# A change to a kernel

A Trainium2 kernel in Tile. Each change is traced through the code before it is run; then its result is given, and at the end why.

## The inputs

From the reference program:

~~~python
D_MODEL = 1024
BATCH = 1
SEQ = 256
DEPTH = 2
RET_HEADS = 4
RET_QK_DIM = D_MODEL // RET_HEADS
RET_V_DIM = 2 * RET_QK_DIM
RET_QK_TOTAL = RET_HEADS * RET_QK_DIM
RET_V_TOTAL = RET_HEADS * RET_V_DIM
RET_IN_COLS = 2 * RET_QK_TOTAL + 2 * RET_V_TOTAL
RET_CHUNK = 128
ROPE_BASE = 10000.0
CONV_WIDTH = 3
D_FF = 7 * D_MODEL // 2
N_EXPERTS = 8
TOP_K = 2
NORM_EPS = 1e-6
kernel_name = "hybrid_retention_shortconv_moe"
_drawn_inputs = setup_inputs
def setup_inputs(seed: int = 0) -> dict:
    key = jax.random.key(seed)
    ks = jax.random.split(key, 24)
    def w(k, shape, fan_in):
        return jax.random.normal(k, shape, jnp.float32) * (fan_in ** -0.5)
    def gain(k):
        return 1.0 + 0.02 * jax.random.normal(k, (D_MODEL,), jnp.float32)
    return {
        "x": jax.random.normal(ks[0], (BATCH, SEQ, D_MODEL), jnp.float32),
        "norm_mix0": gain(ks[1]),
        "ret_w_in": w(ks[2], (D_MODEL, RET_IN_COLS), D_MODEL),
        "ret_w_out": w(ks[3], (RET_V_TOTAL, D_MODEL), RET_V_TOTAL),
        "norm_ffn0": gain(ks[4]),
        "ffn_w_gate": w(ks[5], (D_MODEL, D_FF), D_MODEL),
        "ffn_w_up": w(ks[6], (D_MODEL, D_FF), D_MODEL),
        "ffn_w_down": w(ks[7], (D_FF, D_MODEL), D_FF),
        "norm_mix1": gain(ks[8]),
        "conv_w_in": w(ks[9], (D_MODEL, 3 * D_MODEL), D_MODEL),
        "conv_w": w(ks[10], (CONV_WIDTH, D_MODEL), CONV_WIDTH),
        "conv_w_out": w(ks[11], (D_MODEL, D_MODEL), D_MODEL),
        "norm_ffn1": gain(ks[12]),
        "moe_router": w(ks[13], (D_MODEL, N_EXPERTS), D_MODEL),
        "moe_w_gate": w(ks[14], (N_EXPERTS, D_MODEL, D_FF), D_MODEL),
        "moe_w_up": w(ks[15], (N_EXPERTS, D_MODEL, D_FF), D_MODEL),
        "moe_w_down": w(ks[16], (N_EXPERTS, D_FF, D_MODEL), D_FF),
        "norm_final": gain(ks[17]),
    }
def setup_inputs(seed=0):
    import zlib
    import numpy as np
    out = dict(_drawn_inputs(seed))
    spreads = {}
    factors = {}
    for name, (base, spread) in spreads.items():
        noise = np.random.default_rng([zlib.crc32(name.encode()), seed]).standard_normal(out[name].shape)
        drawn = base * np.exp(spread * noise) if base else spread * noise
        out[name] = __import__('jax').numpy.asarray(drawn.astype(out[name].dtype))
    for name, factor in factors.items():
        out[name] = (out[name] * factor).astype(out[name].dtype)
    return out
~~~

## The kernel

This version passes the check below. Parts that the changes do not touch are left out, as marked.

~~~python
from contextlib import ExitStack
import numpy as np
import concourse.bass as bass
import concourse.tile as tile
from concourse import mybir
F32 = mybir.dt.float32
F32R = mybir.dt.float32r
I32 = mybir.dt.int32
BF16 = mybir.dt.bfloat16
AF = mybir.ActivationFunctionType
OP = mybir.AluOpType
AX = mybir.AxisListType
P = 128
S = 256
D = 1024
NE = 8
NU = 14
EPS = 1e-6
N_DENSE = 90
N_MOE = 3 * NU * NE
NPC = N_DENSE + N_MOE
C_ID, C_COS, C_SIN, C_MASK = 0, 128, 384, 640
C_IOTA, C_LT, C_ONES, C_TRI, C_E = 2176, 2304, 2432, 2560, 2624
C_ALL = 2640
R_BUFS = 14
H_BUFS = 4
L_BUFS = 4
LA = 2
WARM = 6
WARM0 = 8
WARM2 = 3
COUNT_AT = 10
MU = 7
CAP = 96
NG = CAP // 32
def consumption_order():
    order = list(range(N_DENSE))
    for s in range(MU * NE):
        order += [N_DENSE + 6 * s + i for i in range(4)]
        if s:
            order += [N_DENSE + 6 * s - 2, N_DENSE + 6 * s - 1]
    return order + [NPC - 2, NPC - 1]
class Trunk:
    def __init__(self, ctx, tc, w, x, gT, gfin, convw, router, cst, eoh, out):
        self.ctx, self.tc, self.nc = ctx, tc, tc.nc
        self.w, self.x, self.convw, self.gfin = w, x, convw, gfin
        self.router, self.cst, self.eoh, self.out, self.gT_dram = router, cst, eoh, out, gT
        self.order = consumption_order()
        pool = lambda name, bufs, **k: ctx.enter_context(tc.tile_pool(name=name, bufs=bufs, **k))
        self.rawp = pool("raw", R_BUFS)
        self.com = pool("common", 1)
        self.sm = pool("small", 4)
        self.dense = ExitStack()
        pool = lambda name, bufs, **k: self.dense.enter_context(tc.tile_pool(name=name, bufs=bufs, **k))
        self.hp = pool("wh", H_BUFS, side="right")
        self.lp = pool("wl", L_BUFS, side="right")
        self.accp = pool("acc", 4, space=bass.MemoryType.PSUM)
        self.psp = pool("ps", 4, space=bass.MemoryType.PSUM)
        self.raw, self.W = {}, {}
# ... lines 60 to 62 left out
    def moe_pools(self):
        self.dense.close()
        pool = lambda name, **k: self.ctx.enter_context(self.tc.tile_pool(name=name, reuse_waits="tile", **k))
        self.xp = pool("x", bufs=1, side="right")
        self.gup = pool("gu", bufs=4, space=bass.MemoryType.PSUM)
        self.accp = pool("macc", bufs=2, space=bass.MemoryType.PSUM)
        self.psp = pool("mps", bufs=2, space=bass.MemoryType.PSUM)
    def ps(self):
        return self.psp.tile([P, 512], F32, name="ps")
    def bank(self):
        return self.accp.tile([P, 512], F32, name="acc")
    def banks(self):
        return [[self.bank(), self.bank()] for _ in range(2)]
    def dma_next(self, t=None):
        j = self.n_dma
        if j >= NPC:
            return
        if t is None:
            t = self.rawp.tile([P, 2048], F32, name="raw")
        else:
            self.extra.add(j)
        cuts = [slice(0, 2048)]
        if j < 2:
            cuts = [slice(0, 1024), slice(1024, 2048)]
        elif j == NPC - 1:
            cuts = [slice(0, 1024), slice(1024, 2048)]
        for f in cuts:
            self.nc.sync.dma_start(t[:, f], self.w[self.order[j]][:, f])
        self.raw[j] = t
        self.n_dma += 1
    def split_next(self, later=None):
        n = self.n_split
        j, half = divmod(n, 2)
        self.W[n] = h, l = self.hp.tile([P, 1024], F32R, name="wh"), self.lp.tile([P, 1024], F32R, name="wl")
        self.n_split += 1
        r = self.raw[j][:, half * 1024:(half + 1) * 1024]
        self.nc.scalar.activation(h, r, AF.Copy)
        def rest(eng):
            eng.tensor_tensor(l, r, h.bitcast(F32), op=OP.subtract)
            if half:
                self.dma_next()
# ... lines 104 to 107 left out
    def ahead(self, n):
        while self.n_split <= min(n, self.limit):
            self.split_next()
    def get(self, piece, half, nk):
        n = 2 * piece + half
        self.ahead(n + self.la)
        return [t.rearrange("p (k c) -> p k c", k=nk) for t in self.W[n]]
    def mm(self, out, lhsT, rhs, start, stop):
        self.nc.tensor.matmul(out, lhsT, rhs, start=start, stop=stop)
    def split(self, h, l, src, scale=None):
        nc = self.nc
        if scale is None:
            nc.scalar.activation(h, src, AF.Copy)
            nc.vector.tensor_tensor(l, src, h.bitcast(F32), op=OP.subtract)
        else:
            nc.scalar.activation(h, src, AF.Copy, scale=scale)
            nc.vector.scalar_tensor_tensor(l, src, scale, h.bitcast(F32), op0=OP.mult, op1=OP.subtract)
    def splits(self, parts):
        nc = self.nc
        for h, l, src, scale in parts:
            nc.scalar.activation(h, src, AF.Copy, scale=scale)
        for h, l, src, scale in parts:
            nc.vector.scalar_tensor_tensor(l, src, scale, h.bitcast(F32), op0=OP.mult, op1=OP.subtract)
    def setup(self):
        nc = self.nc
        self.h = self.com.tile([P, 2, D], F32, name="h")
        self.ident = self.com.tile([P, 128], F32, name="ident")
        self.gT = self.com.tile([P, 4, 8], F32, name="gT")
        self.mhalf = self.com.tile([P, 1], F32, name="mhalf")
        nc.vector.memset(self.mhalf, -0.5)
        self.junk = self.com.tile([P, 512], BF16, name="junk")
        self.zero = self.com.tile([P, 512], BF16, name="zero")
# ... lines 140 to 143 left out
        for tb in range(2):
# ... lines 145 to 152 left out
    def warm(self, n):
        p = self.ps()
        for _ in range(n):
            self.nc.tensor.matmul(p, self.zero[:, 0:P], self.zero, start=True, stop=True)
    def late_setup(self):
        nc = self.nc
        self.cm = self.com.tile([P, C_ALL - C_IOTA], F32, name="cm")
        self.gR = self.com.tile([P, 8, 8], F32, name="gR")
        nc.scalar.dma_start(self.cm, self.cst[:, C_IOTA:C_ALL])
        nc.scalar.dma_start(self.gR, self.router)
    def new_xT(self):
        return [self.com.tile([P, 8, 256], F32R, name="xT", bufs=3) for _ in range(2)]
    def powr(self, out, src):
        self.nc.gpsimd.tensor_tensor(out, src, self.mhalf, op=OP.pow)
    def stats(self, tb):
        nc = self.nc
        ss = self.sm.tile([P, 4], F32, name="ss")
        for hf in range(2):
            nc.scalar.activation(self.junk, self.h[:, tb, hf * 512:(hf + 1) * 512], AF.Square,
                                 accum_out=ss[:, hf:hf + 1])
        return self.rstd(ss)
    def rstd(self, ss):
        nc = self.nc
        nc.vector.tensor_tensor(ss[:, 2:3], ss[:, 0:1], ss[:, 1:2], op=OP.add)
        nc.vector.tensor_scalar(ss[:, 2:3], ss[:, 2:3], 1.0 / D, EPS, op0=OP.mult, op1=OP.add)
        r = self.sm.tile([P, 1], F32, name="rs")
        self.powr(r, ss[:, 2:3])
        return r
    def to_T(self, n, xT, gi):
        nc = self.nc
        tb, q = divmod(n, 2)
        p = self.ps().rearrange("p (k t) -> p k t", k=4)
        for k in range(4):
            kb = 4 * q + k
            nc.tensor.transpose(p[:, k], self.h[:, tb, kb * P:(kb + 1) * P], self.ident)
        t = slice(tb * P, (tb + 1) * P)
        return lambda: self.splits([(xT[0][:, 4 * q + k, t], xT[1][:, 4 * q + k, t], p[:, k],
                                     self.gT[:, gi, 4 * q + k:4 * q + k + 1]) for k in range(4)])
    def add(self, n, accs):
        tb, hf = divmod(n, 2)
        hs = self.h[:, tb, hf * 512:(hf + 1) * 512]
        self.nc.vector.tensor_tensor(hs, hs, accs[tb][hf], op=OP.add)
    def stationary_w(self, piece, xT, early=False):
        o = self.ps().rearrange("p (j t) -> p j t", j=2)
        for j in range(2):
            W = self.get(piece, j, 8)
# ... lines 199 to 207 left out
    def gate_up(self, piece, x, ntb, mid=None, steps=None, first=2):
        o = [self.ps() for _ in range(ntb)]
        def part(half, tb):
            WH, WL = self.get(piece + half // 2, half % 2, 2)
            for k in range(2):
                kb = 2 * half + k
                self.mm(o[tb], x(0, kb, tb), WH[:, k], kb == 0, False)
                self.mm(o[tb], x(1, kb, tb), WH[:, k], False, False)
            for k in range(2):
                kb = 2 * half + k
                self.mm(o[tb], x(0, kb, tb), WL[:, k], False, kb == 7)
# ... lines 219 to 232 left out
    ALL = ((0, 0), (0, 1), (1, 0), (1, 1))
    def rows(self, piece, y, accs, units, first, last, mid=None):
        for k in range(2):
            if k and mid is not None:
                mid()
            WH, WL = self.get(piece, k, 2)
            for tb, hf in units:
                self.mm(accs[tb][hf], y(0, k, tb), WH[:, hf], first and k == 0, False)
                self.mm(accs[tb][hf], y(1, k, tb), WH[:, hf], False, False)
            for tb, hf in units:
                self.mm(accs[tb][hf], y(0, k, tb), WL[:, hf], False, last and k == 1)
    def finish(self, piece, y, accs, trans, order=(0, 2, 1, 3), hold=1):
# ... lines 245 to 256 left out
    def swiglu(self, pool, o, rs):
        nc = self.nc
        hs = []
        for p, r in zip(o, rs):
            sg = pool.tile([P, 256], F32, name="sg", bufs=len(o))
            nc.scalar.activation(sg, p[:, 0:256], AF.Silu, scale=r)
            h = pool.tile([P, 256], F32, name="hid", bufs=len(o))
            nc.vector.scalar_tensor_tensor(h, p[:, 256:512], r, sg, op0=OP.mult, op1=OP.mult)
            hs.append(h)
        return hs
    def hid_T(self, pool, hs, out=None):
        nc = self.nc
        ntb = len(hs)
        p = self.ps()[:, 0:ntb * 256].rearrange("p (k t) -> p k t", k=2)
        for tb in range(ntb):
            for k in range(2):
                nc.tensor.transpose(p[:, k, tb * P:(tb + 1) * P], hs[tb][:, k * P:(k + 1) * P], self.ident)
        hH, hL = out or [pool.tile([P, 2, ntb * P], F32R, name=n, bufs=ntb) for n in ("hH", "hL")]
        self.split(hH, hL, p)
        return lambda a, k, tb: (hH, hL)[a][:, k, tb * P:(tb + 1) * P]
    def retention(self, base, rp, after):
        nc = self.nc
        xT = self.new_xT()
        cs = rp.tile([P, 2, 256], F32, name="cs")
        ev = [self.to_T(n, xT, 0) for n in range(2)]
        ev[0]()
        accs = self.banks()
# ... lines 284 to 286 left out
        def rotary(o, name):
            a = rp.tile([P, 2, 256], F32, name="tmp", bufs=2)
            b = rp.tile([P, 2, 256], F32, name="tmp", bufs=2)
            nc.vector.tensor_tensor(a, o, cos, op=OP.mult)
            nc.vector.tensor_tensor(b, o, sin, op=OP.mult)
            r = rp.tile([P, 2, 256], F32, name=name)
            nc.vector.tensor_tensor(r[:, 0], a[:, 0], b[:, 1], op=OP.subtract)
            nc.vector.tensor_tensor(r[:, 1], b[:, 0], a[:, 1], op=OP.add)
            return r
        def transpose_o(og):
            oT = self.com.tile([P, 2, 4, 256], F32R, name="xT", bufs=3)
            for tb in range(2):
                p = self.ps().rearrange("p (k t) -> p k t", k=4)
                for k in range(4):
                    nc.tensor.transpose(p[:, k], og[tb][:, k * P:(k + 1) * P], self.ident)
                f = (slice(None), slice(None), slice(tb * P, (tb + 1) * P))
                self.split(oT[:, 0][f], oT[:, 1][f], p)
            return [lambda a, k, tb, q=q: oT[:, a, 2 * q + k, tb * P:(tb + 1) * P] for q in range(2)]
        x = lambda a, kb, tb: xT[a][:, kb, tb * P:(tb + 1) * P]
        at = base
        prev = oT = None
        for hd in range(4):
            mask = rp.tile([P, 384], F32, name="mask")
            nc.scalar.dma_start(mask, self.cst[:, C_MASK + hd * 384:C_MASK + (hd + 1) * 384])
            if hd == 0:
                def step0():
                    self.to_T(2, xT, 0)()
                def step1():
                    ev[1]()
                def step3():
                    self.to_T(3, xT, 0)()
                    nc.scalar.dma_start(cs, self.cst[:, C_COS:C_COS + 512].rearrange("p (a t) -> p a t", a=2))
# ... lines 319 to 321 left out
                for r in rs:
                    r2 = self.sm.tile([P, 1], F32, name="r2")
# ... lines 324 to 333 left out
            vH = rp.tile([P, 2, 512], F32R, name="vH")
            vL = rp.tile([P, 2, 512], F32R, name="vL")
# ... lines 336 to 342 left out
            sH = rp.tile([P, 384], F32R, name="sH")
            sL = rp.tile([P, 384], F32R, name="sL")
            def scores():
                sp = self.ps()
                for d in range(2):
                    self.mm(sp[:, 0:256], kT[:, d, 0:P], qT[:, d], d == 0, d == 1)
                for d in range(2):
                    self.mm(sp[:, 256:384], kT[:, d, P:256], qT[:, d, P:256], d == 0, d == 1)
                sm = rp.tile([P, 384], F32, name="tmp", bufs=2)
                for tb, f in ((0, slice(0, 256)), (1, slice(256, 384))):
                    nc.vector.scalar_tensor_tensor(sm[:, f], sp[:, f], rs[tb], mask[:, f],
                                                   op0=OP.mult, op1=OP.mult)
                self.split(sH, sL, sm)
# ... lines 356 to 358 left out
            for tb in range(2):
                sg = rp.tile([P, 512], F32, name="tmp", bufs=2)
# ... lines 361 to 363 left out
            for tb in range(2):
# ... lines 365 to 371 left out
                ss = self.sm.tile([P, 4], F32, name="ss")
# ... lines 373 to 376 left out
                og = rp.tile([P, 512], F32, name="og", bufs=2)
# ... lines 378 to 388 left out
    def ffn(self, base, fp, xT, after, ev):
        x = lambda a, kb, tb: xT[a][:, kb, tb * P:(tb + 1) * P]
        ev()
        accs = self.banks()
        at = base
        hs = rs = None
        for u in range(NU):
            box = {}
            def mid():
                if hs is not None:
                    box["T"] = self.hid_T(fp, hs)
            if u == 0:
                rs = []
                def step1():
                    self.to_T(3, xT, 1)()
                    rs.append(self.stats(0))
# ... lines 405 to 410 left out
            if u:
                def last():
                    box["last"] = self.hid_T(fp, hs)
                self.rows(at, box["T"], accs, self.ALL, u == 1, False, last if u == NU - 1 else None)
                at += 1
        return self.finish(at, box["last"], accs, after, hold=2)
    def conv(self, base, vp, xT, after, ev):
        nc = self.nc
        wc = vp.tile([P, 8, 3], F32, name="wc")
        nc.scalar.dma_start(wc, self.convw)
        late = [self.to_T(n, xT, 2) for n in (1, 3)]
        for f in [ev] + late:
            f()
        accs = self.banks()
        u = vp.tile([P, 2, 258], F32, name="u")
        nc.vector.memset(u[:, :, 0:2], 0.0)
        c = u[:, :, 2:258]
        rows = vp.tile([P, 2, 256], F32, name="rows")
        r1 = rows[:, 0:1].to_broadcast([P, 2, 256])
        r2 = rows[:, 1:2].to_broadcast([P, 2, 256])
        at = base
        y = None
        parts = lambda yT, ys: self.split(yT[0], yT[1], ys)
        of = lambda yT: lambda a, k, tb: yT[a][:, k, tb * P:(tb + 1) * P]
        for cp in range(4):
# ... lines 436 to 451 left out
            ys = vp.tile([P, 2, 256], F32, name="ysb")
# ... lines 453 to 462 left out
            if cp == 3:
                last = self.com.tile([P, 2, 2, 256], F32R, name="xT", bufs=3)
# ... lines 465 to 469 left out
            y = [vp.tile([P, 2, 256], F32R, name=n) for n in ("yH", "yL")] if cp < 3 else last
        y = of(y)
        return self.finish(at, y, accs, after, (0, 1, 2, 3))
    def plain_T(self, n):
        nc = self.nc
        if n == 0:
            self.tT = self.com.tile([P, 8, 256], F32, name="xT", bufs=3)
        tb, q = divmod(n, 2)
# ... lines 478 to 482 left out
        def ev():
            nc.scalar.activation(self.tT[:, 4 * q:4 * q + 4, tb * P:(tb + 1) * P], p, AF.Copy)
            nc.scalar.activation(tH, h, AF.Copy)
            nc.gpsimd.tensor_tensor(tL, h, tH.bitcast(F32), op=OP.subtract)
            if n == 1:
                self.rs0 = self.stats(0)
        return ev
    def moe(self, base, ev, mp):
        nc, tc = self.nc, self.tc
        cm, gR, tT = self.cm, self.gR, self.tT
        iota, LT, ones = (cm[:, c - C_IOTA:c - C_IOTA + 128] for c in (C_IOTA, C_LT, C_ONES))
# ... lines 494 to 496 left out
        small = lambda name, shape: mp.tile([P] + shape, F32, name=name)
        lg, sel, off, pos, gts = (small(n, [2, 8]) for n in ("lg", "sel", "off", "pos", "gts"))
        rs = []
        pl = [self.bank() for _ in range(2)]
        def logits(tb, q):
            for kb in range(4 * q, 4 * q + 4):
                self.mm(pl[tb][:, 0:8], tT[:, kb, tb * P:(tb + 1) * P], gR[:, kb], kb == 0, kb == 7)
        def select(tb):
# ... lines 505 to 507 left out
            c1 = mp.tile([P, 8, 8], F32, name="c1")
            c2 = mp.tile([P, 8, 8], F32, name="c2")
            rank = mp.tile([P, 8], F32, name="rank")
# ... lines 511 to 517 left out
        def positions():
            self.mm(pp[:, 8:16], LT, sel[:, 1], False, True)
            nc.vector.tensor_scalar(off, sel, -1000.0, 1000.0, op0=OP.mult, op1=OP.add)
            nc.vector.tensor_tensor(pos, off, pp[:, 0:16].rearrange("p (a b) -> p a b", a=2), op=OP.add)
        def one_hot(pr, t):
            nc.vector.tensor_tensor(t, iota[:, None, None, :].to_broadcast([P, 2, 2, P]),
                                    pos[:, :, 2 * pr:2 * pr + 2, None].to_broadcast([P, 2, 2, P]), op=OP.is_equal)
        new_oneh = lambda: mp.tile([P, 2, 2, P], F32R, name="oneh")
        PS = {0: new_oneh()}
        mx = small("mx", [2])
        ex = small("ex", [2, 8])
        def gates1():
            for tb in range(2):
                nc.vector.tensor_scalar(lg[:, tb], lg[:, tb], rs[tb], None, op0=OP.mult)
            nc.vector.tensor_reduce(mx, lg, axis=AX.X, op=OP.max)
            nc.vector.tensor_tensor(ex, lg, mx[:, :, None].to_broadcast([P, 2, 8]), op=OP.subtract)
            nc.gpsimd.tensor_tensor(ex, ebase, ex, op=OP.pow)
        def gates2():
            nc.vector.tensor_tensor(ex, ex, sel, op=OP.mult)
            nc.vector.tensor_reduce(mx, ex, axis=AX.X, op=OP.add)
            nc.vector.reciprocal(mx, mx)
            nc.vector.tensor_tensor(gts, ex, mx[:, :, None].to_broadcast([P, 2, 8]), op=OP.mult)
        fl = small("fl", [2, 8])
        fr = small("fr", [1])
        def overflow1():
            nc.vector.tensor_scalar(fl, pos, CAP - 0.5, None, op0=OP.is_gt)
            nc.vector.tensor_tensor(fl, fl, sel, op=OP.mult)
            nc.vector.tensor_reduce(fr, fl, axis=AX.XY, op=OP.add)
        def overflow2():
            p = self.ps()
            self.mm(p[:, 0:1], ones, fr, True, True)
            self.ovf = mp.tile([P, 1], I32, name="ovf")
            return lambda: nc.vector.tensor_copy(self.ovf, p[:, 0:1])
        PT, XP, GS, RR = {}, {}, {}, {}
        def gather(pr, kb, which=(0, 1)):
            a, b = which[0], which[-1] + 1
            p = self.ps()
            o = p[:, 0:(b - a) * CAP].rearrange("p (e t) -> p e t", t=CAP)
            for tb in range(2):
                for src in (tH, tL):
                    self.mm(o, src[:, tb, kb * P:(kb + 1) * P], PS[pr][:, tb, a:b, 0:CAP],
                            tb == 0 and src is tH, tb == 1 and src is tL)
            if pr not in XP:
                XP[pr] = self.xp.tile([P, 8, 2, CAP], F32, name="X", bufs=2)
            nc.vector.scalar_tensor_tensor(XP[pr][:, kb, a:b], o, self.gT[:, 3, kb:kb + 1], RR[pr][:, a:b],
                                           op0=OP.mult, op1=OP.mult)
        def row_factors(pr):
            p = self.ps()
            o = p[:, 0:2 * CAP].rearrange("p (e t) -> p e t", t=CAP)
            for tb in range(2):
                self.mm(o, rs[tb].to_broadcast([P, P]), PS[pr].bitcast(F32)[:, tb, :, 0:CAP], tb == 0, tb == 1)
            RR[pr] = mp.tile([P, 2, CAP], F32, name="rrow", bufs=2)
            nc.vector.tensor_copy(RR[pr], o)
        def slots(pr):
            t = PS[pr].bitcast(F32)
            p = self.ps()
            for i in range(2):
                for tb in range(2):
                    nc.tensor.transpose(p[:, (2 * i + tb) * P:(2 * i + tb + 1) * P], t[:, tb, i], self.ident)
            PT[pr] = mp.tile([P, 2, 2, P], F32R, name="onehT")
            nc.scalar.activation(PT[pr].rearrange("p e b t -> p (e b t)"), p, AF.Copy)
        def slot_gates(pr):
            t = PS[pr].bitcast(F32)
            p = self.ps()
            for i in range(2):
                e = 2 * pr + i
                for tb in range(2):
                    self.mm(p[:, i:i + 1], t[:, tb, i], gts[:, tb, e:e + 1], tb == 0, tb == 1)
            GS[pr] = mp.tile([P, 2], F32, name="gs", bufs=2)
            nc.vector.tensor_copy(GS[pr], p[:, 0:2])
        Y = {}
        def scale_y(e, accs):
            g = GS[e // 2][0:CAP, e % 2:e % 2 + 1]
            yH, yL = (self.xp.tile([P, D], F32R, name=n) for n in ("yH", "yL"))
            raw = self.xp.tile([P, 768], F32, name="yraw")
            q = self.xp.tile([P, 256], F32, name="yq")
            nc.vector.tensor_copy(raw[CAP:P, 0:512], accs[0][CAP:P, :])
            nc.vector.tensor_copy(raw[CAP:P, 512:768], accs[1][CAP:P, 0:256])
            for i in range(NG):
                nc.scalar.dma_start(q[32 * i:32 * i + 32], raw[CAP:P, 256 * i:256 * i + 256])
            for a, n, at in ((accs[0], 512, 0), (accs[1], 256, 512)):
                f = slice(at, at + n)
                self.split(yH[0:CAP, f], yL[0:CAP, f], a[0:CAP, 0:n], g)
            Y[e] = yH, yL
            def rest():
                self.split(yH[0:CAP, 768:D], yL[0:CAP, 768:D], q[0:CAP], g)
            return rest
        def scatter(e, hf, tb):
            f = slice(hf * 512, (hf + 1) * 512)
            p = self.ps()
            for a in range(2):
                self.mm(p, PT[e // 2][0:CAP, e % 2, tb], Y[e][a][0:CAP, f], a == 0, a == 1)
            nc.vector.tensor_tensor(self.h[:, tb, f], self.h[:, tb, f], p, op=OP.add)
        rs.append(self.rs0)
        logits(0, 0)
        logits(0, 1)
        last = self.plain_T(3)
# ... lines 615 to 619 left out
        for _ in range(2):
            self.dma_next(self.com.tile([P, 2048], F32, name="xT", bufs=3))
# ... lines 622 to 631 left out
        for kb in range(8):
            gather(0, kb, (0,))
        late = {}
        def extras(s):
            e, u = divmod(s, MU)
            pr = e // 2
            if s == 0:
                return {1: gates1}
            if s == 1:
                return {1: gates2}
            if s == 2:
                return {1: overflow1, 2: lambda: overflow2()()}
            if e and u in (1, 2):
                hf = u - 1
                f = {1: lambda: scatter(e - 1, hf, 0), 2: lambda: scatter(e - 1, hf, 1)}
                if u == 1:
                    f[3] = late.pop(e - 1)
                elif e % 2 and pr < 3:
                    def nxt():
                        PS[pr + 1] = new_oneh()
                        one_hot(pr + 1, PS[pr + 1])
                        row_factors(pr + 1)
                    f[3] = nxt
                return f
            if u > 2 and (e == 0 or e % 2 and pr < 3):
                a = (0, (1,)) if e == 0 else (pr + 1, (0, 1))
                f = {q: (lambda kb: lambda: gather(a[0], kb, a[1]))(2 * u - 7 + q) for q in (1, 2)}
                if e == 0 and u == 3:
                    f[3] = lambda: slots(0)
                if e == 0 and u == 4:
                    f[3] = lambda: slot_gates(0)
                return f
            if e and e % 2 == 0 and u == 5:
                return {1: lambda: slots(pr), 2: lambda: slot_gates(pr)}
            return {}
        at = base
        hid = accs = None
        for s in range(MU * NE):
            e, u = divmod(s, MU)
            hooks = extras(s)
            box = {}
            if hid is not None:
                hooks[0] = lambda: box.update(T=self.moe_hid_T(hid))
            if s == COUNT_AT:
                n_over = nc.values_load(self.ovf[0:1, 0:1], min_val=0, max_val=NE * S)
            o = self.moe_gate_up(at, XP[e // 2][:, :, e % 2], hooks)
            at += 4
            new = self.moe_swiglu(o)
            if hid is not None:
                if u == 1:
                    accs = [self.bank(), self.bank()]
                self.moe_down(at, box["T"], accs, (s - 1) % MU)
                at += 2
                if u == 0:
                    late[e - 1] = scale_y(e - 1, accs)
            hid = new
        gfin = self.com.tile([P, D], F32, name="xT", bufs=3)
        nc.sync.dma_start(gfin, bass.AP(tensor=self.gfin.tensor, offset=self.gfin.offset, ap=[[0, P], [1, D]]))
        self.moe_down(at, self.moe_hid_T(hid), accs, MU - 1)
        last = NE - 1
        rest = scale_y(last, accs)
        ss = self.sm.tile([P, 2, 2], F32, name="ss2")
        y = self.com.tile([P, 2, D], F32, name="xT", bufs=3)
        cols = [slice(hf * 512, (hf + 1) * 512) for hf in range(2)]
        def squares(hf):
            for tb in range(2):
                nc.scalar.activation(self.junk, self.h[:, tb, cols[hf]], AF.Square, accum_out=ss[:, tb, hf:hf + 1])
        for tb in range(2):
            scatter(last, 0, tb)
        squares(0)
        rest()
        for tb in range(2):
            nc.gpsimd.tensor_tensor(y[:, tb, cols[0]], self.h[:, tb, cols[0]], gfin[:, cols[0]], op=OP.mult)
        for tb in range(2):
            scatter(last, 1, tb)
        squares(1)
        r = self.sm.tile([P, 2], F32, name="rfin")
        nc.vector.tensor_tensor(r, ss[:, :, 0], ss[:, :, 1], op=OP.add)
        nc.vector.tensor_scalar(r, r, 1.0 / D, EPS, op0=OP.mult, op1=OP.add)
        nc.gpsimd.tensor_tensor(r, r, self.mhalf.to_broadcast([P, 2]), op=OP.pow)
        for tb in range(2):
            for hf in range(2):
                f = y[:, tb, cols[hf]]
                if hf:
                    nc.vector.scalar_tensor_tensor(f, self.h[:, tb, cols[hf]], r[:, tb:tb + 1], gfin[:, cols[hf]],
                                                   op0=OP.mult, op1=OP.mult)
                else:
                    nc.scalar.activation(f, f, AF.Copy, scale=r[:, tb:tb + 1])
                nc.sync.dma_start(self.out[tb * P:(tb + 1) * P, cols[hf]], f)
        self.fallback(n_over, mp, pos, gts, rs, tH, tL, iota)
    def moe_piece(self, at, hook=None):
        if at not in self.extra:
            self.dma_next()
        if hook is not None:
            hook()
    def moe_gate_up(self, at, X, hooks):
        A, B = (self.gup.tile([P, 512], F32, name="gu") for _ in range(2))
        o = (A[:, 0:256], A[:, 256:512], B[:, 0:256])
        for q in range(4):
            w = self.raw[at + q].rearrange("p (k j c) -> p k j c", k=2, j=4)
            for k in range(2):
                kb = 2 * q + k
                for g in range(NG):
                    for j in range(4):
                        self.mm(o[g][32 * j:32 * j + 32], X[:, kb, 32 * g:32 * g + 32], w[:, k, j],
                                kb == 0 and g != 1, kb == 7 and g != 0)
            self.moe_piece(at + q, hooks.get(q))
        return A.rearrange("p (g u c) -> p g u c", g=2, u=2), B[:, 0:256].rearrange("p (g u c) -> p g u c", g=1, u=2)
    def moe_swiglu(self, o):
        nc = self.nc
        sg, hid = (self.xp.tile([P, NG, P], F32, name=n, bufs=2) for n in ("sg", "hid"))
        for p, f in zip(o, (slice(0, 2), slice(2, 3))):
            nc.scalar.activation(sg[:, f], p[:, :, 0], AF.Silu)
            nc.vector.tensor_tensor(hid[:, f], p[:, :, 1], sg[:, f], op=OP.mult)
        return hid
    def moe_hid_T(self, hid):
        p = self.ps()[:, 0:NG * P].rearrange("p (g t) -> p g t", g=NG)
        for g in range(NG):
            self.nc.tensor.transpose(p[:, g], hid[:, g], self.ident)
        T = self.xp.tile([P, NG, P], F32, name="hT", bufs=2)
        self.nc.scalar.activation(T, p, AF.Copy)
        return T
    def moe_down(self, at, T, accs, u):
        for d in range(2):
            w = self.raw[at + d].rearrange("p (k c) -> p k c", k=2)
            for k in range(2):
                j = 2 * d + k
                first, last = u == 0 and j == 0, u == MU - 1 and j == 3
                for r in range(3):
                    o = accs[r // 2][:, r % 2 * 256:r % 2 * 256 + 256]
                    for t in range(4):
                        g, c = (t, r) if t < 3 else (r, 3)
                        self.mm(o[32 * t:32 * t + 32], T[:, g, 32 * j:32 * j + 32], w[:, k, 256 * c:256 * c + 256],
                                first and r != 1, last and r != 0)
            self.moe_piece(at + d)
    def fallback(self, n, mp, pos, gts, rs, tH, tL, iota):
        nc, tc = self.nc, self.tc
        wm = self.w[N_DENSE:NPC].rearrange("(e k) p c -> e k p c", e=NE)
        with tc.If(n > 0):
            for low in range(CAP, S, P):
                self.over(low, wm, mp, pos, gts, rs, tH, tL, iota)
            gf = self.com.tile([P, D], F32, name="xT", bufs=3)
            nc.sync.dma_start(gf, bass.AP(tensor=self.gfin.tensor, offset=self.gfin.offset, ap=[[0, P], [1, D]]))
            for tb in range(2):
                r = self.stats(tb)
                y = self.com.tile([P, D], F32, name="xT", bufs=3)
                nc.vector.scalar_tensor_tensor(y, self.h[:, tb], r, gf, op0=OP.mult, op1=OP.mult)
                nc.sync.dma_start(self.out[tb * P:(tb + 1) * P], y)
    def over(self, low, wm, mp, pos, gts, rs, tH, tL, iota):
        nc, tc = self.nc, self.tc
        with tc.For_i(0, NE, 1) as e:
            oh = mp.tile([P, 2, 8], F32, name="oh")
            for tb in range(2):
                nc.gpsimd.dma_start(oh[:, tb], self.eoh[bass.ds(e, 1)].rearrange("a p c -> p (a c)"))
            col = mp.tile([P, 2, 2], F32, name="col")
            for i, src in enumerate((pos, gts)):
                m = mp.tile([P, 2, 8], F32, name="colm")
# ... lines 789 to 791 left out
            one = mp.tile([P, 2, P], F32, name="oneh")
            for tb in range(2):
                nc.vector.tensor_scalar(one[:, tb], iota, col[:, 0, tb:tb + 1], None, op0=OP.is_equal)
            xT = self.com.tile([P, 16, P], F32, name="xT", bufs=3)
# ... lines 796 to 811 left out
            for tb in range(2):
                self.mm(pg[:, 1:2], one[:, tb], rs[tb], tb == 0, tb == 1)
            gs = mp.tile([P, 2], F32, name="gs", bufs=2)
            nc.vector.tensor_copy(gs, pg[:, 0:2])
            acc = [self.bank(), self.bank()]
            wt = self.com.tile([P, 2048], F32, name="xT", bufs=3)
            hid = self.com.tile([P, 2, 512], F32, name="xT", bufs=3)
            def piece(k):
                nc.sync.dma_start(wt, wm[bass.ds(e, 1), k].rearrange("a p c -> p (a c)"))
                return wt
            for u in range(MU):
                o = [self.gup.tile([P, 512], F32, name="gu") for _ in range(2)]
# ... lines 824 to 849 left out
    def run(self):
        tc = self.tc
        self.setup()
        xT = {}
        def after(gi):
            def f(n):
                if gi not in xT:
                    xT[gi] = self.new_xT()
                return self.to_T(n, xT[gi], gi)
            return f
        pool = lambda name: tc.tile_pool(name=name, bufs=1, reuse_waits="tile")
# ... lines 861 to 865 left out
        self.tH, self.tL = (tp.tile([P, 2, D], F32R, name=n) for n in ("tH", "tL"))
# ... lines 867 to 869 left out
def body(ctx, tc, *args):
    t = Trunk(ctx, tc, *args)
    ctx.enter_context(tc.manual_schedule())
    t.run()
# ... lines 874 to 885 left out
        at = C_MASK + hd * 384
        for jb, cols, o in ((0, i, 0), (1, i[:, P:], 256)):
# ... lines 888 to 901 left out
    def put(m, nkb):
        w[n[0]].reshape(P, nkb, 2048 // nkb)[:] = m.reshape(nkb, P, 2048 // nkb).transpose(1, 0, 2)
        n[0] += 1
    def put2(m):
        w[n[0]].reshape(P, 2, 8, P)[:] = m.reshape(8, P, 2, P).transpose(1, 2, 0, 3)
        n[0] += 1
# ... lines 908 to 919 left out
    def gate_up(g, u, k):
        for q in range(2):
            t = w[n[0]].reshape(P, 4, 2, 256)
            for i, m in enumerate((g, u)):
                t[:, :, i] = m[q * 512:(q + 1) * 512, k * 256:(k + 1) * 256].reshape(4, P, 256).transpose(1, 0, 2)
            n[0] += 1
# ... lines 926 to 948 left out
def kernel(**inputs):
# ... lines 950 to 965 left out
    aps = [nc.dram_tensor("in_" + k, v.shape, F32, kind="ExternalInput").ap() for k, v in ins.items()]
    out = nc.dram_tensor("out_0", (S, D), F32, kind="ExternalOutput").ap()
# ... lines 968 to 972 left out
~~~

## The check

Each version is built for the chip and then run in the instruction-level simulator with its race detector on. The run must end, and the outputs must be finite and agree with the reference within bounds. A version can fail by a data race, a semaphore race, a deadlock, NaN or inf, wrong values, a read of memory that it has not written, or a refusal by the build. The simulator fills memory that was never written with NaN and refuses most reads of bytes that still belong to an earlier tile. Tile gives a tile its slot at its first write; tiles of one tag take their slots in the order in which the code first writes them, while other ready work may be reordered; a deadlock over slots is found when the kernel is built.

## Change 1, to the kernel above

~~~diff
--- before.py
+++ after.py
@@ -64,9 +64,12 @@
         self.dense.close()
         pool = lambda name, **k: self.ctx.enter_context(self.tc.tile_pool(name=name, reuse_waits="tile", **k))
         self.xp = pool("x", bufs=1, side="right")
-        self.gup = pool("gu", bufs=4, space=bass.MemoryType.PSUM)
-        self.accp = pool("macc", bufs=2, space=bass.MemoryType.PSUM)
+        gup = pool("gu", bufs=1, space=bass.MemoryType.PSUM)
+        self.gu = [[gup.tile([P, 512], F32, name=f"gu{i}{j}") for j in "ab"] for i in range(2)]
+        self.macc = [gup.tile([P, 512], F32, name=f"macc{i}") for i in range(2)]
         self.psp = pool("mps", bufs=2, space=bass.MemoryType.PSUM)
+        for t in (self.gu[0][1], self.gu[1][1], self.macc[1]):
+            self.nc.tensor.matmul(t, self.zero[:, 0:P], self.zero, start=True, stop=True)
     def ps(self):
         return self.psp.tile([P, 512], F32, name="ps")
     def bank(self):
@@ -538,16 +541,19 @@
             nc.vector.reciprocal(mx, mx)
             nc.vector.tensor_tensor(gts, ex, mx[:, :, None].to_broadcast([P, 2, 8]), op=OP.mult)
         fl = small("fl", [2, 8])
-        fr = small("fr", [1])
+        fr = small("fr", [9])
         def overflow1():
+            nc.vector.tensor_scalar(fl, pos, 63.5, None, op0=OP.is_gt)
+            nc.vector.tensor_tensor(fl, fl, sel, op=OP.mult)
+            nc.vector.tensor_tensor(fr[:, 0:8], fl[:, 0], fl[:, 1], op=OP.add)
             nc.vector.tensor_scalar(fl, pos, CAP - 0.5, None, op0=OP.is_gt)
             nc.vector.tensor_tensor(fl, fl, sel, op=OP.mult)
-            nc.vector.tensor_reduce(fr, fl, axis=AX.XY, op=OP.add)
+            nc.vector.tensor_reduce(fr[:, 8:9], fl, axis=AX.XY, op=OP.add)
         def overflow2():
             p = self.ps()
-            self.mm(p[:, 0:1], ones, fr, True, True)
-            self.ovf = mp.tile([P, 1], I32, name="ovf")
-            return lambda: nc.vector.tensor_copy(self.ovf, p[:, 0:1])
+            self.mm(p[:, 0:9], ones, fr, True, True)
+            self.ovf = mp.tile([P, 9], I32, name="ovf")
+            nc.vector.tensor_scalar(self.ovf, p[:, 0:9], 0.5, None, op0=OP.is_gt)
         PT, XP, GS, RR = {}, {}, {}, {}
         def gather(pr, kb, which=(0, 1)):
             a, b = which[0], which[-1] + 1
@@ -586,22 +592,52 @@
             GS[pr] = mp.tile([P, 2], F32, name="gs", bufs=2)
             nc.vector.tensor_copy(GS[pr], p[:, 0:2])
         Y = {}
-        def scale_y(e, accs):
-            g = GS[e // 2][0:CAP, e % 2:e % 2 + 1]
-            yH, yL = (self.xp.tile([P, D], F32R, name=n) for n in ("yH", "yL"))
-            raw = self.xp.tile([P, 768], F32, name="yraw")
-            q = self.xp.tile([P, 256], F32, name="yq")
-            nc.vector.tensor_copy(raw[CAP:P, 0:512], accs[0][CAP:P, :])
-            nc.vector.tensor_copy(raw[CAP:P, 512:768], accs[1][CAP:P, 0:256])
-            for i in range(NG):
-                nc.scalar.dma_start(q[32 * i:32 * i + 32], raw[CAP:P, 256 * i:256 * i + 256])
-            for a, n, at in ((accs[0], 512, 0), (accs[1], 256, 512)):
-                f = slice(at, at + n)
-                self.split(yH[0:CAP, f], yL[0:CAP, f], a[0:CAP, 0:n], g)
-            Y[e] = yH, yL
+        def scale_y(e):
+            raw = self.xp.tile([P, NG, 256], F32, name="yraw")
+            y = self.xp.tile([P, D], F32, name="y")
+            nc.vector.tensor_copy(raw[:, 0:2].rearrange("p g c -> p (g c)"), self.macc[0])
+            nc.vector.tensor_copy(raw[:, 2], self.macc[1][:, 0:256])
+            for q in range(4):
+                for g in range(NG):
+                    nc.scalar.dma_start(y[32 * g:32 * g + 32, 256 * q:256 * q + 256], raw[32 * q:32 * q + 32, g])
             def rest():
-                self.split(yH[0:CAP, 768:D], yL[0:CAP, 768:D], q[0:CAP], g)
+                Y[e] = [self.xp.tile([P, D], F32R, name=n) for n in ("yH", "yL")]
+                self.split(Y[e][0][0:CAP], Y[e][1][0:CAP], y[0:CAP], GS[e // 2][0:CAP, e % 2:e % 2 + 1])
             return rest
+        def last_slots(tb):
+            if tb == 0:
+                t = self.com.tile([P, 4, NG, P], F32R, name="xT", bufs=3)
+                PT[8], four = t[:, 0:2], t[:, 2:4]
+                PS[8] = four.bitcast(F32)
+                for i in range(2):
+                    o = PS[3].bitcast(F32)[:, i, 1, 0:CAP].rearrange("p (g t) -> p g t", g=NG)
+                    nc.vector.tensor_copy(four[:, i].rearrange("p g (q t) -> p g q t", q=4),
+                                          o[:, :, None, :].to_broadcast([P, NG, 4, 32]))
+            p = self.ps()
+            for g in range(NG):
+                nc.tensor.transpose(p[:, g * P:(g + 1) * P], PS[8][:, tb, g], self.ident)
+            nc.scalar.activation(PT[8][:, tb], p[:, 0:NG * P].rearrange("p (g t) -> p g t", g=NG), AF.Copy)
+        def last_gates():
+            p = self.ps()
+            for g in range(NG):
+                for tb in range(2):
+                    self.mm(p[:, g:g + 1], PS[8][:, tb, g], gts[:, tb, 7:8], tb == 0, tb == 1)
+            GS[8] = mp.tile([P, NG], F32, name="gs4")
+            nc.vector.tensor_copy(GS[8], p[:, 0:NG])
+        def last_scatter():
+            yH, yL = (self.xp.tile([P, NG, 256], F32R, name=n) for n in ("yH", "yL"))
+            outs = [self.gu[0] + self.gu[1], self.macc + [self.ps(), self.ps()]]
+            for g in range(NG):
+                src = self.macc[g // 2][:, g % 2 * 256:g % 2 * 256 + 256]
+                self.split(yH[:, g], yL[:, g], src, GS[8][:, g:g + 1])
+            for tb in range(2):
+                for g in range(NG):
+                    for i, y in enumerate((yH, yL)):
+                        for q in range(4):
+                            f = slice(32 * q, 32 * q + 32)
+                            self.mm(outs[tb][q][:, 0:256], PT[8][f, tb, g], y[f, g],
+                                    g == 0 and i == 0, g == NG - 1 and i == 1)
+            return outs
         def scatter(e, hf, tb):
             f = slice(hf * 512, (hf + 1) * 512)
             p = self.ps()
@@ -635,37 +671,35 @@
         def extras(s):
             e, u = divmod(s, MU)
             pr = e // 2
+            f = {}
             if s == 0:
-                return {1: gates1}
-            if s == 1:
-                return {1: gates2}
-            if s == 2:
-                return {1: overflow1, 2: lambda: overflow2()()}
-            if e and u in (1, 2):
-                hf = u - 1
-                f = {1: lambda: scatter(e - 1, hf, 0), 2: lambda: scatter(e - 1, hf, 1)}
-                if u == 1:
-                    f[3] = late.pop(e - 1)
-                elif e % 2 and pr < 3:
-                    def nxt():
-                        PS[pr + 1] = new_oneh()
-                        one_hot(pr + 1, PS[pr + 1])
-                        row_factors(pr + 1)
-                    f[3] = nxt
-                return f
-            if u > 2 and (e == 0 or e % 2 and pr < 3):
+                f = {1: gates1}
+            elif s == 1:
+                f = {1: gates2, 2: overflow1}
+            elif s == 2:
+                f = {1: overflow2}
+            elif u == 1:
+                f = {2: late.pop(e - 1), 3: lambda: scatter(e - 1, 0, 0)}
+            elif u == 2:
+                f = {1: lambda: scatter(e - 1, 0, 1), 2: lambda: scatter(e - 1, 1, 0), 3: lambda: scatter(e - 1, 1, 1)}
+            elif u in (3, 4, 5) and (e == 0 or e % 2 and pr < 3):
                 a = (0, (1,)) if e == 0 else (pr + 1, (0, 1))
-                f = {q: (lambda kb: lambda: gather(a[0], kb, a[1]))(2 * u - 7 + q) for q in (1, 2)}
-                if e == 0 and u == 3:
-                    f[3] = lambda: slots(0)
-                if e == 0 and u == 4:
-                    f[3] = lambda: slot_gates(0)
-                return f
-            if e and e % 2 == 0 and u == 5:
-                return {1: lambda: slots(pr), 2: lambda: slot_gates(pr)}
-            return {}
+                def nxt():
+                    PS[pr + 1] = new_oneh()
+                    one_hot(pr + 1, PS[pr + 1])
+                    row_factors(pr + 1)
+                if e and u == 3:
+                    f[1] = nxt
+                for i in range(2 if u == 3 else 3):
+                    kb = {3: 0, 4: 2, 5: 5}[u] + i
+                    f[i + 2 if u == 3 else i + 1] = (lambda kb: lambda: gather(a[0], kb, a[1]))(kb)
+            elif u == 6 and e % 2 == 0:
+                f = {1: lambda: slots(pr), 2: lambda: slot_gates(pr)}
+            elif e == NE - 1 and u == 5:
+                f = {1: lambda: last_slots(0), 2: lambda: last_slots(1), 3: last_gates}
+            return f
         at = base
-        hid = accs = None
+        hid = None
         for s in range(MU * NE):
             e, u = divmod(s, MU)
             hooks = extras(s)
@@ -673,38 +707,42 @@
             if hid is not None:
                 hooks[0] = lambda: box.update(T=self.moe_hid_T(hid))
             if s == COUNT_AT:
-                n_over = nc.values_load(self.ovf[0:1, 0:1], min_val=0, max_val=NE * S)
-            o = self.moe_gate_up(at, XP[e // 2][:, :, e % 2], hooks)
-            at += 4
-            new = self.moe_swiglu(o)
+                n_over = nc.values_load(self.ovf[0:1, 8:9], min_val=0, max_val=1)
+            X = XP[e // 2][:, :, e % 2]
+            self.moe_gate_up(at, X, s, (0, 1), hooks)
+            late_gu = lambda: self.moe_gate_up(at, X, s, (2,), {})
             if hid is not None:
-                if u == 1:
-                    accs = [self.bank(), self.bank()]
-                self.moe_down(at, box["T"], accs, (s - 1) % MU)
-                at += 2
-                if u == 0:
-                    late[e - 1] = scale_y(e - 1, accs)
-            hid = new
+                d = at + 4
+                self.moe_down(d, box["T"], (s - 1) % MU, (0, 1))
+                late_down = lambda: self.moe_down(d, box["T"], (s - 1) % MU, (2,))
+                late_down()
+            late_gu()
+            for i in range(4 if hid is None else 6):
+                self.moe_piece(at + i)
+            at += 4 if hid is None else 6
+            hid = self.moe_swiglu(s)
+            if e and u == 0:
+                late[e - 1] = scale_y(e - 1)
         gfin = self.com.tile([P, D], F32, name="xT", bufs=3)
         nc.sync.dma_start(gfin, bass.AP(tensor=self.gfin.tensor, offset=self.gfin.offset, ap=[[0, P], [1, D]]))
-        self.moe_down(at, self.moe_hid_T(hid), accs, MU - 1)
-        last = NE - 1
-        rest = scale_y(last, accs)
+        T = self.moe_hid_T(hid)
+        self.moe_down(at, T, MU - 1, (0, 1, 2))
         ss = self.sm.tile([P, 2, 2], F32, name="ss2")
         y = self.com.tile([P, 2, D], F32, name="xT", bufs=3)
         cols = [slice(hf * 512, (hf + 1) * 512) for hf in range(2)]
         def squares(hf):
             for tb in range(2):
                 nc.scalar.activation(self.junk, self.h[:, tb, cols[hf]], AF.Square, accum_out=ss[:, tb, hf:hf + 1])
-        for tb in range(2):
-            scatter(last, 0, tb)
-        squares(0)
-        rest()
-        for tb in range(2):
-            nc.gpsimd.tensor_tensor(y[:, tb, cols[0]], self.h[:, tb, cols[0]], gfin[:, cols[0]], op=OP.mult)
-        for tb in range(2):
-            scatter(last, 1, tb)
-        squares(1)
+        outs = last_scatter()
+        for hf in range(2):
+            for tb in range(2):
+                for q in range(2 * hf, 2 * hf + 2):
+                    hs = self.h[:, tb, q * 256:(q + 1) * 256]
+                    nc.vector.tensor_tensor(hs, hs, outs[tb][q][:, 0:256], op=OP.add)
+            squares(hf)
+            if hf == 0:
+                for tb in range(2):
+                    nc.gpsimd.tensor_tensor(y[:, tb, cols[0]], self.h[:, tb, cols[0]], gfin[:, cols[0]], op=OP.mult)
         r = self.sm.tile([P, 2], F32, name="rfin")
         nc.vector.tensor_tensor(r, ss[:, :, 0], ss[:, :, 1], op=OP.add)
         nc.vector.tensor_scalar(r, r, 1.0 / D, EPS, op0=OP.mult, op1=OP.add)
@@ -719,27 +757,27 @@
                     nc.scalar.activation(f, f, AF.Copy, scale=r[:, tb:tb + 1])
                 nc.sync.dma_start(self.out[tb * P:(tb + 1) * P, cols[hf]], f)
         self.fallback(n_over, mp, pos, gts, rs, tH, tL, iota)
-    def moe_piece(self, at, hook=None):
+    def moe_piece(self, at):
         if at not in self.extra:
             self.dma_next()
-        if hook is not None:
-            hook()
-    def moe_gate_up(self, at, X, hooks):
-        A, B = (self.gup.tile([P, 512], F32, name="gu") for _ in range(2))
+    def moe_gate_up(self, at, X, s, groups, hooks):
+        A, B = self.gu[s % 2]
         o = (A[:, 0:256], A[:, 256:512], B[:, 0:256])
         for q in range(4):
             w = self.raw[at + q].rearrange("p (k j c) -> p k j c", k=2, j=4)
             for k in range(2):
                 kb = 2 * q + k
-                for g in range(NG):
+                for g in groups:
                     for j in range(4):
                         self.mm(o[g][32 * j:32 * j + 32], X[:, kb, 32 * g:32 * g + 32], w[:, k, j],
                                 kb == 0 and g != 1, kb == 7 and g != 0)
-            self.moe_piece(at + q, hooks.get(q))
-        return A.rearrange("p (g u c) -> p g u c", g=2, u=2), B[:, 0:256].rearrange("p (g u c) -> p g u c", g=1, u=2)
-    def moe_swiglu(self, o):
-        nc = self.nc
-        sg, hid = (self.xp.tile([P, NG, P], F32, name=n, bufs=2) for n in ("sg", "hid"))
+            if q in hooks:
+                hooks[q]()
+    def moe_swiglu(self, s):
+        nc = self.nc
+        A, B = self.gu[s % 2]
+        o = (A.rearrange("p (g u c) -> p g u c", g=2, u=2), B[:, 0:256].rearrange("p (g u c) -> p g u c", g=1, u=2))
+        sg, hid = (self.xp.tile([P, NG, P], F32, name=n, bufs=b) for n, b in (("sg", 1), ("hid", 2)))
         for p, f in zip(o, (slice(0, 2), slice(2, 3))):
             nc.scalar.activation(sg[:, f], p[:, :, 0], AF.Silu)
             nc.vector.tensor_tensor(hid[:, f], p[:, :, 1], sg[:, f], op=OP.mult)
@@ -751,19 +789,17 @@
         T = self.xp.tile([P, NG, P], F32, name="hT", bufs=2)
         self.nc.scalar.activation(T, p, AF.Copy)
         return T
-    def moe_down(self, at, T, accs, u):
+    def moe_down(self, at, T, u, groups):
         for d in range(2):
-            w = self.raw[at + d].rearrange("p (k c) -> p k c", k=2)
+            w = self.raw[at + d].rearrange("p (k q c) -> p k q c", k=2, q=4)
             for k in range(2):
                 j = 2 * d + k
                 first, last = u == 0 and j == 0, u == MU - 1 and j == 3
-                for r in range(3):
-                    o = accs[r // 2][:, r % 2 * 256:r % 2 * 256 + 256]
-                    for t in range(4):
-                        g, c = (t, r) if t < 3 else (r, 3)
-                        self.mm(o[32 * t:32 * t + 32], T[:, g, 32 * j:32 * j + 32], w[:, k, 256 * c:256 * c + 256],
-                                first and r != 1, last and r != 0)
-            self.moe_piece(at + d)
+                for g in groups:
+                    o = self.macc[g // 2][:, g % 2 * 256:g % 2 * 256 + 256]
+                    for q in range(4):
+                        self.mm(o[32 * q:32 * q + 32], T[:, g, 32 * j:32 * j + 32], w[:, k, q],
+                                first and g != 1, last and g != 0)
     def fallback(self, n, mp, pos, gts, rs, tH, tL, iota):
         nc, tc = self.nc, self.tc
         wm = self.w[N_DENSE:NPC].rearrange("(e k) p c -> e k p c", e=NE)
@@ -813,14 +849,14 @@
                 self.mm(pg[:, 1:2], one[:, tb], rs[tb], tb == 0, tb == 1)
             gs = mp.tile([P, 2], F32, name="gs", bufs=2)
             nc.vector.tensor_copy(gs, pg[:, 0:2])
-            acc = [self.bank(), self.bank()]
+            acc = self.macc
             wt = self.com.tile([P, 2048], F32, name="xT", bufs=3)
             hid = self.com.tile([P, 2, 512], F32, name="xT", bufs=3)
             def piece(k):
                 nc.sync.dma_start(wt, wm[bass.ds(e, 1), k].rearrange("a p c -> p (a c)"))
                 return wt
             for u in range(MU):
-                o = [self.gup.tile([P, 512], F32, name="gu") for _ in range(2)]
+                o = self.gu[0]
                 for q in range(4):
                     t = piece(6 * u + q).rearrange("p (k j i c) -> p k j i c", k=2, j=4, i=2)
                     for k in range(2):
~~~

### Trace

1. Hunks in order.
- `moe_pools`: pools `gu` (bufs 4) and `macc` (bufs 2) become six fixed PSUM tiles `gu0a, gu0b, gu1a, gu1b, macc0, macc1` in one pool with bufs 1. The line `self.accp = pool("macc", ...)` is removed. `mps` keeps 2 banks. Three zero matmuls are added.
- `fr` grows to [P, 9], `ovf` to [P, 9] I32, written by `tensor_scalar ... is_gt` from `p[:, 0:9]`.
- `scale_y`: copies `macc` to `yraw` [P, 3, 256], then 12 DMAs into `y` [P, D]. New `last_slots`, `last_gates`, `last_scatter` use `PT[8]`, `PS[8]`, `GS[8]`, tags `xT`, `yH`, `yL`.
- `extras`: hooks move to other `s`, `u`.
- Main loop: groups (0, 1) are issued before group 2; `moe_piece` moves to the end of the trip; `n_over` reads `ovf[0:1, 8:9]`.
- Tail: `last_scatter` writes eight PSUM tiles that are added into `self.h`.
- `moe_gate_up`, `moe_swiglu`, `moe_down`: fixed tiles, `sg` bufs 1, new output layout.
- `over`: `acc = self.macc`, `o = self.gu[0]`.

2. Names after the first hunk. Does anything still call `self.bank()` once `accp` is no longer rebound? `__init__` binds `self.accp = pool("acc", 4, space=bass.MemoryType.PSUM)` through `self.dense.enter_context`. `moe_pools` opens with `self.dense.close()`, which exits `wh`, `wl`, `acc` and `ps`. The old code then rebound both `accp` and `psp`; the new code rebinds only `psp`. The diff replaces two `bank()` calls: `accs = [self.bank(), self.bank()]` in the loop and `acc = [self.bank(), self.bank()]` in `over`. A third stands at the head of `moe`, and no hunk touches it: `pl = [self.bank() for _ in range(2)]`. `bank` is `self.accp.tile([P, 512], F32, name="acc")`. The tiles are written by `logits`: `self.mm(pl[tb][:, 0:8], ...)`, called as `logits(0, 0)` and `logits(0, 1)`.

3. Which pool does `pl` come from? The call of `moe_pools` is not printed; it lies in `run` or in the left-out lines of `moe`. Two orders are possible.
- `moe_pools` before `pl`: `pl` asks the exited `acc` pool for a tile at trace time. A closed pool owns no slots, and PSUM has none to spare: six tiles plus two `mps` slots fill the 8 banks. The build stops there.
- `moe_pools` after `pl`, in the gap following `last = self.plain_T(3)`: `pl` gets dense banks as before, provided both token blocks' logits are traced before the close, and nothing changes.

Printed evidence: `moe` receives its pool `mp` from `run`, as the other stages do. `self.xp` is first needed in `gather`, after the gap. The two `self.dma_next(self.com.tile(..., name="xT"))` calls stand in that gap too. `finish` for the conv hands back `ev` and leaves later `plain_T` calls to `moe`; those use PSUM `ps` tiles, of either pool. `pl` takes exactly 2 tiles, which matches the old `macc` bufs 2 and also fits the dense bufs 4. The printed lines leave the order open, so this stays a suspicion and is not a finding.

4. Bank count. `gu` pool: six distinct tags, each 512 × 4 = 2048 bytes, one bank each. `mps`: 2. The total is 8, equal to the 8 banks per partition that the Trainium skill's "PSUM — Partial Sum Buffer" gives. The old total was 4 + 2 + 2 = 8. The zero matmuls read `self.zero` (BF16, set up in `setup`) and define columns 256:512 of the three half-used tiles.

5. Accumulation flags. `start` clears the bits of the whole bank on the quadrants written. Gate/up, kb = 0: g = 0 starts each quadrant j of A, then g = 1 writes columns 256:512 without start onto cleared bits and overwrites. g = 2 alone uses B and starts at kb = 0 in `late_gu`. Down, u = 0, j = 0: g = 0 starts `macc0` quadrants q = 0..3, g = 1 overwrites, `late_down` starts `macc1`. At s = 7, `(s - 1) % MU` = 6 ends expert 0 and `scale_y(0)` reads `macc` in that trip; s = 8 restarts with u = 0. Every group opens on cleared bits.

6. Weight ring, `R_BUFS = 14`. At s = 0 four pieces are consumed, afterwards six: `at..at+3` gate/up, `d = at + 4`, `d + 1` down, matching `consumption_order`. `dma_next` now runs after all readers of the trip. A trip needs six pieces already issued; while pieces remain, each trip issues one per consumed piece that is not in `self.extra`, so the lead of about 14 remains. Last: 4 + 55 × 6 = 334, and the tail takes 334 and 335 of 336.

7. Hook order. `gates2`, `overflow1` at s = 1; `overflow2` at s = 2; `values_load` at s = 10. For e = 0, gathers cover kb 0,1 (u = 3), 2,3,4 (u = 4), 5,6,7 (u = 5), before s = 7 reads `XP[0][:, :, 1]`. `slots(0)` and `slot_gates(0)` run at s = 6; `rest` at s = 8 reads `GS[0]`. For e = 1, `nxt` at s = 10 takes the single `oneh` slot after its last readers at s = 6. `slots(1)` at s = 20 replaces `onehT` after the scatters of expert 1 at s = 15, 16. `PS[3]` is made at s = 38 and is still live at s = 54 for `last_slots`. Each read has its writer earlier.

8. `scale_y` layout. `macc` partition 32q + t, group g holds slot 32g + t, columns 256q. The DMA `y[32 * g.., 256 * q..] <- raw[32 * q.., g]` restores slot-major rows 0:96, and `rest` reads `y[0:CAP]` only. SBUF grows by 3 KiB (`y` 4096 against `yq` 1024 bytes), and `sg` gives back 1536; the total cannot be formed.

9. `last_slots` and `last_gates`. The tile is 4 × 3 × 128 × 4 = 6144 bytes, inside the 8192-byte `xT` slot. `four` repeats the 32 slots of group g four times, so row 32q + t of `PT[8][:, tb, g]` is slot 32g + t, the layout of `macc`; `GS[8]` matches. Tag `xT` has 3 slots: this tile, `gfin`, `y`. The first write of `y` follows the adds of hf = 0, and the fallback's tiles come after the tile's release. No slot cycle appears.

10. `last_scatter`. Row tile q writes `outs[tb][q]`, four different banks per tb, so row tiles share no bank. tb = 1 writes `macc` after all three `split` reads of it. Operands `PT[8][f, tb, g]` and `y[f, g]` are float32r, start together at 0, 32, 64, 96, K = 32, output on 128 partitions. "TensorE: Matmul & The Clock Gate" allows those tile positions. For float32r operands on a row tile at a non-zero position the Trainium skill does not say; the unchanged float32r matmuls printed all start at partition 0, so this operand form is new and open to refusal.

11. Weighing. Steps 4 to 9 show consistent data flow, flags and slots, so races, NaN and wrong values have little support. Two build-time risks remain: the untouched `pl = [self.bank() ...]` on a pool that is no longer rebound, met first if `moe_pools` precedes it, and the row-tiled float32r matmuls of `last_scatter`. Neither is settled by printed lines, but both end in a refusal on every schedule, and together they outweigh a pass. The forecast is a refusal by the build.

Verdict before the run: the build refuses it (chance of passing: 40 in 100).

### Result

The version passed the check. It also gave the right result on a Trainium2 chip.

## Why change 1 passed

A near version failed with a data race:

~~~text
PsumBankConflict: PSUM bank conflict (core 0): PE WRITE(gu0a_4743) and the earlier PE WRITE(gu0a_4743) both use PSUM bank 0, partitions 0-31, and nothing orders them: the earlier instruction is PE instruction #11415 and engine PE is only synchronized with PE instructions through #11402. PSUM collision: two Tensor Engine matmuls from different row tiles (stationary operands at SBUF partitions 0 and 32, tiling mode 32x128) write the same PSUM bank quadrant (partitions 0-127 and 0-127) without ordering. The PE array runs different row tiles of one tiling mode concurrently; on trn2 this is NRT error 1004 (PSUM_COLLISION) at 4 or more fp32 columns per matmul and silently wrong sums at 1-2 columns [cut]
~~~

From that version to this one:

~~~diff
--- before.py
+++ after.py
@@ -627,17 +627,15 @@
         def last_scatter():
             yH, yL = (self.xp.tile([P, NG, 256], F32R, name=n) for n in ("yH", "yL"))
-            outs = self.gu
-            for tb in range(2):
-                for hf in range(2):
-                    nc.tensor.matmul(outs[tb][hf], self.zero[:, 0:P], self.zero, start=True, stop=False)
+            outs = [self.gu[0] + self.gu[1], self.macc + [self.ps(), self.ps()]]
             for g in range(NG):
                 src = self.macc[g // 2][:, g % 2 * 256:g % 2 * 256 + 256]
                 self.split(yH[:, g], yL[:, g], src, GS[8][:, g:g + 1])
-                for tb in range(2):
+            for tb in range(2):
+                for g in range(NG):
                     for i, y in enumerate((yH, yL)):
-                        for q in (0, 2, 1, 3):
+                        for q in range(4):
                             f = slice(32 * q, 32 * q + 32)
-                            self.mm(outs[tb][q // 2][:, q % 2 * 256:q % 2 * 256 + 256], PT[8][f, tb, g], y[f, g],
-                                    False, g == NG - 1 and i == 1 and q % 2 == 1)
+                            self.mm(outs[tb][q][:, 0:256], PT[8][f, tb, g], y[f, g],
+                                    g == 0 and i == 0, g == NG - 1 and i == 1)
             return outs
         def scatter(e, hf, tb):
@@ -739,6 +737,7 @@
         for hf in range(2):
             for tb in range(2):
-                hs = self.h[:, tb, cols[hf]]
-                nc.vector.tensor_tensor(hs, hs, outs[tb][hf], op=OP.add)
+                for q in range(2 * hf, 2 * hf + 2):
+                    hs = self.h[:, tb, q * 256:(q + 1) * 256]
+                    nc.vector.tensor_tensor(hs, hs, outs[tb][q][:, 0:256], op=OP.add)
             squares(hf)
             if hf == 0:
~~~

The most fragile place is `last_scatter`, where four K = 32 row tiles, `f = slice(32 * q, 32 * q + 32)`, each write all 128 partitions. The deciding rule comes from the Trainium skill, "PSUM — Partial Sum Buffer", and the message repeats it: matmuls from different row tiles of one tiling mode must not write one bank quadrant without ordering.

The line that keeps it is `outs = [self.gu[0] + self.gu[1], self.macc + [self.ps(), self.ps()]]`, used as `outs[tb][q][:, 0:256]`. That is eight tiles in eight banks, and each bank is written by a single row tile q. Each bank holds one group of 3 × 2 = 6 matmuls, opened by `g == 0 and i == 0`. The `tb` loop now follows all three `split` calls, so `macc` is read before tb = 1 overwrites it.

The near version wrote `outs[tb][q // 2]`, two row tiles per bank. The message names two PE writes to `gu0a_4743`, bank 0, with stationary operands at partitions 0 and 32. With `outs = self.gu`, `gu0a` is `outs[0][0]`, so these are q = 0 and q = 1 of tb = 0, in columns 0:256 and 256:512. Disjoint columns and the order `(0, 2, 1, 3)` did not order them. The message gives error 1004 at 4 or more columns, and these write 256; that version on a chip: not run.

The trace in hindsight. Step 11 went wrong: "Neither is settled by printed lines, but both end in a refusal on every schedule, and together they outweigh a pass." Two suspicions that steps 3 and 10 had left open were counted as faults.

Step 10 called the float32r row-tile operands "new and open to refusal" only because no rule and no earlier use in the printed code was found. The printed facts in that same step, matching start partitions 0, 32, 64, 96 and one bank per row tile, met every stated rule.

Step 3 hung on the unprinted call of `moe_pools`. The diff held a hint: it drops `self.accp` and replaces two `self.bank()` calls while leaving `pl = [self.bank() for _ in range(2)]`, which fits a call after `pl`; the pass makes that order likely. The passing version has neither fault.

Step 8's "grows by 3 KiB" is the gross figure; net of `sg` it is 1536 bytes.

To carry over. Where a change packs K = 32 row-tile matmuls into PSUM, list the bank that each row tile writes and check that no two of one tiling mode write one bank quadrant without ordering, whatever their columns. A suspicion that rests on an unprinted line or on a missing rule does not outweigh accesses that the printed lines close.
